# A change to a kernel

A Trainium2 kernel in raw Bass. Each change is traced through the code before it is run; then its result is given, and at the end why.

## The inputs

From the reference program:

~~~python
D_MODEL = 1024
BATCH = 1
SEQ = 1024
DEPTH = 1
D_MIX = D_MODEL
C_CONV = D_MIX // 2
V_HEAD = 64
N_HEADS = (D_MIX - C_CONV) // V_HEAD
QK_NOPE = 64
QK_ROPE = 32
QK_HEAD = QK_NOPE + QK_ROPE
Q_LORA = D_MODEL // 4
KV_LORA = D_MODEL // 8
CONV_K = 31
CONV_PAD = CONV_K // 2
D_FF = 256 * ((8 * D_MODEL // 3 + 255) // 256)
N_MOD = 9
W_IN_COLS = 2 * C_CONV + Q_LORA + KV_LORA + QK_ROPE
ROPE_THETA = 10000.0
Q_BLOCK = 128
EPS = 1e-6
kernel_name = "hybrid_conv_mla_macaron_adaln_encoder"
_drawn_inputs = setup_inputs
def setup_inputs(seed: int = 0) -> dict:
    key = jax.random.key(seed)
    ks = jax.random.split(key, 24)
    def w(k, shape, fan_in):
        return jax.random.normal(k, shape, jnp.float32) * (fan_in ** -0.5)
    def gain(k, shape):
        return 1.0 + 0.01 * jax.random.normal(k, shape, jnp.float32)
    def bias(k, shape):
        return 0.01 * jax.random.normal(k, shape, jnp.float32)
    L = DEPTH
    return {
        "x": jax.random.normal(ks[0], (BATCH, SEQ, D_MODEL), jnp.float32),
        "c": jax.random.normal(ks[1], (BATCH, D_MODEL), jnp.float32),
        "positions": jnp.broadcast_to(jnp.arange(SEQ, dtype=jnp.int32), (BATCH, SEQ)),
        "w_ada": w(ks[2], (L, D_MODEL, N_MOD * D_MODEL), D_MODEL),
        "b_ada": bias(ks[3], (L, N_MOD * D_MODEL)),
        "ffn1_wg": w(ks[4], (L, D_MODEL, D_FF), D_MODEL),
        "ffn1_wu": w(ks[5], (L, D_MODEL, D_FF), D_MODEL),
        "ffn1_wd": w(ks[6], (L, D_FF, D_MODEL), D_FF),
        "w_in": w(ks[7], (L, D_MODEL, W_IN_COLS), D_MODEL),
        "g_q_lat": gain(ks[8], (L, Q_LORA)),
        "g_kv_lat": gain(ks[9], (L, KV_LORA)),
        "w_q_up": w(ks[10], (L, Q_LORA, N_HEADS * QK_HEAD), Q_LORA),
        "w_kv_up": w(ks[11], (L, KV_LORA, N_HEADS * (QK_NOPE + V_HEAD)), KV_LORA),
        "g_q_head": gain(ks[12], (L, QK_HEAD)),
        "g_k_head": gain(ks[13], (L, QK_HEAD)),
        "conv_w": w(ks[14], (L, CONV_K, 1, C_CONV), CONV_K),
        "conv_b": bias(ks[15], (L, C_CONV)),
        "g_conv_ln": gain(ks[16], (L, C_CONV)),
        "b_conv_ln": bias(ks[17], (L, C_CONV)),
        "w_out": w(ks[18], (L, D_MIX, D_MODEL), D_MIX),
        "ffn2_wg": w(ks[19], (L, D_MODEL, D_FF), D_MODEL),
        "ffn2_wu": w(ks[20], (L, D_MODEL, D_FF), D_MODEL),
        "ffn2_wd": w(ks[21], (L, D_FF, D_MODEL), D_FF),
        "g_final": gain(ks[22], (L, D_MODEL)),
    }
def setup_inputs(seed=0):
    import zlib
    import numpy as np
    out = dict(_drawn_inputs(seed))
    spreads = {}
    factors = {'b_ada': 4.855,
     'g_q_lat': 8.0,
     'g_kv_lat': 8.0,
     'g_q_head': 8.0,
     'g_k_head': 8.0,
     'conv_b': 8.0,
     'g_conv_ln': 8.0,
     'b_conv_ln': 8.0,
     'g_final': 5.628}
    for name, (base, spread) in spreads.items():
        noise = np.random.default_rng([zlib.crc32(name.encode()), seed]).standard_normal(out[name].shape)
        drawn = base * np.exp(spread * noise) if base else spread * noise
        out[name] = __import__('jax').numpy.asarray(drawn.astype(out[name].dtype))
    for name, factor in factors.items():
        out[name] = (out[name] * factor).astype(out[name].dtype)
    return out
~~~

## The kernel

This version passes the check below. Parts that the changes do not touch are left out, as marked.

~~~python
from contextlib import ExitStack
import numpy as np
import concourse.bass as bass
from concourse import mybir
from concourse.alu_op_type import AluOpType as ALU
ACT = mybir.ActivationFunctionType
AX_X = mybir.AxisListType.X
F32 = mybir.dt.float32
F32R = mybir.dt.float32r
I32 = mybir.dt.int32
P = 128
HALF = 512
# ... lines 13 to 15 left out
def build(nc, A, out):
# ... lines 17 to 35 left out
    N_MOD = A["w_ada"].shape[2] // D
    SH1, S1, G1, SHM, SMX, GM, SH2, S2, G2 = range(N_MOD)
# ... lines 38 to 50 left out
    with ExitStack() as ctx:
        def sem(name):
            return ctx.enter_context(nc.semaphore(name))
        def region(size, *variants):
            made = []
            for v in variants:
                with ExitStack() as inner:
                    used = 0
                    for name, shape, dt in v:
                        used += int(np.prod(shape[1:])) * 4
                        made.append(inner.enter_context(nc.sbuf_tensor(name, shape, dt)))
                    assert used <= size, (v, used, size)
            ctx.enter_context(nc.sbuf_tensor(f"region_{made[0].name}", [P, size // 4], F32))
            return made
        def sb(name, shape, dt=F32):
            return ctx.enter_context(nc.sbuf_tensor(name, shape, dt))
# ... lines 67 to 270 left out
        def act_hi_gu(e, f, g, c, gate_free, ms=(0, 1)):
            for m in ms:
                raw = (rawg, rawu)[m]
                e.wait_ge(*(f.g_in, f.u_in)[m](g * 16 + 16))
                if m == 0 and gate_free is not None:
# ... lines 276 to 289 left out
        def pe_gateup(e, f, n, g, first=False, after={}, ahead=KC, x_at=x_old, bank_free=None):
            for s, (c, h) in enumerate(FIRST_STEPS if first else STEPS):
                if not (first and s < 2):
                    e.wait_ge(*f.mul(g * 4 + s - 1))
                for m in range(2):
                    e.wait_ge(*f.gu_lo(g * (2 * CPG) + (2 * c + m + 1)))
                    bank = 2 * (s % 2) + m
                    if bank_free is not None and s < 2:
# ... lines 298 to 392 left out
        def pe_product(e, f, n, M, k):
            place = product(M, k) - 1
            e.wait_ge(*f.w_lo(place + 1))
            if M == FIRST_M:
# ... lines 397 to 400 left out
                elif k >= K_P6:
                    e.wait_ge(t_lo, n.t_forms + (2 * HC + 2 * (k - K_P6 + 1) if f is fs[0] else 4 * HC))
# ... lines 403 to 424 left out
        def dve_out(e, f, M, what):
# ... lines 426 to 430 left out
            def slot(what):
# ... lines 432 to 436 left out
                elif f is fs[0]:
# ... lines 438 to 730 left out
        def act_norm(e, n, shift, scale, ready, before_unit, before_rows, before_second=None):
# ... lines 732 to 746 left out
            if before_second is not None:
# ... lines 748 to 824 left out
        def sp_ada_piece(e, v, kc):
            if v == G1 and kc < 2:
# ... lines 827 to 830 left out
        def dve_ada_piece(e, v, kc, src=None):
            if src is None:
# ... lines 833 to 894 left out
        def pe_gate1_half(e, h):
            if h == 0:
                e.wait_ge(ada_step, G1 * KC + KC)
# ... lines 898 to 914 left out
        def dve_gate1_row(e, h):
            e.wait_ge(acc_used, 2 * G1 + h - 1)
# ... lines 917 to 933 left out
        def ada_of(f, g):
            v = G1 + g - 2
            return v if f is fs[0] and 2 <= g and v < N_MOD else None
        def made_in(f, g):
            return ada_of(f, g - 1)
# ... lines 939 to 941 left out
        def sp_ffn(e, f, w, rows):
            e.wait_ge(*f.gu_lo(2 * CPG))
            e.dma_start(rawg[:], w[0][:, :, GW:2 * GW]).then_inc(f.g_in.sem, 16)
            if f is fs[0]:
# ... lines 946 to 954 left out
            if f is fs[0]:
                e.wait_ge(*f.gu_mm(4))
                e.dma_start(grow[:], A["b_ada"][:, G1 * D:(G1 + 1) * D].broadcast_to([P, D])).then_inc(g1_in, 16)
# ... lines 958 to 960 left out
            for g in range(1, GROUPS):
                v = ada_of(f, g)
                for m in range(2):
# ... lines 964 to 976 left out
                    pieces = ((0, 1, 2, 3, 4, 5), (6, 7))[m] if v is not None else ()
# ... lines 978 to 987 left out
                for kc in range(2) if ada_of(f, g + 1) is not None else ():
# ... lines 989 to 1042 left out
        def act_start(e, f, n):
# ... lines 1044 to 1049 left out
            def units(several):
                for u, after in zip(several, several[1:] + (None,)):
                    if u == several[0]:
                        act_modulate(e, n, SH1, S1, u)
                    if after is not None:
# ... lines 1055 to 1176 left out
                        rows(c, m, 0, kc, kc == 0, False)
                if m == 0:
                    pe_turn_unit(e, n, 3)
                    pe_turn_unit(e, n, 4)
            pe_block_sum(e, 1)
            def turn_second(i):
                if i == HC - 1:
                    e.wait_ge(mod_ok, 2)
                elif i < HC:
                    e.wait_ge(modulated, n.units + KC - 2 + i)
                pe_turn_unit(e, n, KC + i)
            for kc in range(2, KC):
                if kc == KC - 1:
                    for i in range(HC):
                        turn_second(i)
                e.wait_ge(x_lo, n.cut(0, kc))
                for c in range(CPG):
                    for m in range(2):
                        mm = rows(c, m, 0, kc, False, kc == KC - 1)
                    if kc == KC - 1:
                        mm.then_inc(f.gu_mm.sem, 1)
                if kc == 3:
                    for u in range(5, KC):
                        pe_turn_unit(e, n, u)
                    pe_block_sum(e, 2)
            for c in range(CPG):
                for i in range(KC):
                    kc = n.place(KC + i)[2]
                    if c == 0:
                        if i + HC < KC:
                            turn_second(i + HC)
                        e.wait_ge(x_lo, n.cut(1, kc))
                    for m in range(2):
                        if i == 0:
                            e.wait_ge(*(f.silu, f.mul)[m](c + 1))
                        mm = rows(c, m, 1, kc, i == 0, i == KC - 1)
                mm.then_inc(f.gu_mm.sem, 1)
        def act_ffn(e, f, n):
            if f is fs[1]:
                act_first_group(e, f, n)
            for M in range(FIRST_M, LAST_M + 1):
                gate = M % 2 == 0
                for k in range(PRODUCTS_OF):
                    if k == 0 and not gate:
                        act_gate(e, f, M - 1, "C21")
                    if k == 1:
                        act_first(e, f, M)
                    if gate and k == 2:
                        act_gate(e, f, M, "C11")
                    if gate and k == 6:
                        act_gate(e, f, M, "C22")
                        act_gate(e, f, M, "C12")
                    if M < LAST_M:
                        act_left_hi(e, f, M + 1, k)
                    elif k == PRODUCTS_OF - 1:
                        for n in range(4):
                            act_cut(e, f, n)
        def dve_first_group(e, f, n):
            dve_hidden(e, f, 0)
            dve_cut_x(e, n, range(KC, 2 * KC))
            dve_hidden(e, f, 1)
            for p in (0, 1):
                dve_t(e, n, p)
            for p in (0, 1):
                dve_lo_t(e, n, p)
            dve_hidden(e, f, 2)
            dve_left_lo(e, f, FIRST_M, K_P1)
            dve_left_lo(e, f, FIRST_M, K_P2)
            for p in (2, 3):
                dve_t(e, n, p)
            dve_left_lo(e, f, FIRST_M, K_P3)
            dve_hidden(e, f, 3)
            for p in (2, 3):
                dve_lo_t(e, n, p)
            for k in range(K_P6, PRODUCTS_OF):
                dve_left_lo(e, f, FIRST_M, k)
        def dve_ffn(e, f, n):
            (dve_start_group if f is fs[0] else dve_first_group)(e, f, n)
            for M in range(FIRST_M, LAST_M + 1):
                g, m = divmod(M, 2)
# ... lines 1257 to 1271 stand in the diff
                            dve_row_diag(e, G2)
                        elif k == 2:
                            dve_row_copy(e, 1)
                            e.wait_ge(row_ok, 4)
                            dve_half_row(e, f)
                    if k == 0 and M > FIRST_M:
                        dve_out(e, f, M - 1, "C21")
                    for what in ((), (), ("C11",), (), ("U2",), ("V",), ("C22", "W", "C12"))[k]:
                        dve_out(e, f, M, what)
                    if M < LAST_M:
                        dve_left_lo(e, f, M + 1, k)
                    elif k >= 4:
                        dve_cut(e, f, k - 4)
                    for kc in pieces.get((m, k), ()):
                        dve_ada_piece(e, ada_of(f, g), kc)
            dve_out(e, f, LAST_M, "C21")
            e.wait_ge(*f.row_half(1))
        def pool_ffn(e, f, n):
            if f is fs[1]:
                pool_sums(e, f, n, FIRST_M)
            for M in range(FIRST_M, LAST_M + 1):
                if M < LAST_M:
                    pool_sums(e, f, n, M + 1)
                if M == FIRST_M:
                    pool_hidden_sums(e, f, n, 0, (0, 1))
                elif M % 2 == 0:
                    pool_gated(e, f, M - 1, "C21")
                    pool_hidden_sums(e, f, n, M // 2 - 1, (0, 1))
                else:
                    pool_gated(e, f, M, "C11")
                    pool_gated(e, f, M, "C22")
                    pool_gated(e, f, M, "C12")
            pool_hidden_sums(e, f, n, GROUPS - 1, (0,))
            pool_gated(e, f, LAST_M, "C21")
            pool_hidden_sums(e, f, n, GROUPS - 1, (1,))
        def pe_ffn(e, f, n):
            for M in range(FIRST_M, LAST_M + 1):
                g, m = divmod(M, 2)
                made = made_in(f, g)
                for k in range(PRODUCTS_OF):
                    if f is fs[1] and M == ROW_M and product_bank(M, k) == ROW_BANKS[1]:
                        e.wait_ge(row_ok, 4)
# ... lines 1314 to 1320 stand in the diff
                        pe_row(e, 1)
        NU = 2 * NH
        TURNS = NHD // 2
        AUG = QK + 1
        def at(i, m):
            return (i + m // NU, m % NU)
        def pe_max(e, i, m, p, start=False):
            i, m = at(i, m)
            hp, h = divmod(m, NH)
            t = h * THALF + p
            if p == 0:
                e.wait_ge(qk_lo, i * 8 + (hp * 4 + 3 + h))
            if not start:
                e.wait_ge(s_max, i * 16 + (m * 4 + p))
            elif p >= 2:
                e.wait_ge(s_max, p - 1)
            for b in range(NH):
                mm = e.matmul(ps[:, b + (2 * (p % 2) if start else 0)], qkT[0:QK, hp, 0, HI, t * P:(t + 1) * P],
                              qkT[0:QK, hp, 1, HI, b * HALF:(b + 1) * HALF], start=True, stop=True)
            mm.then_inc(max_mm, 1)
        def dve_max(e, i, m, p, start=False):
            i, m = at(i, m)
            e.wait_ge(max_mm, i * 16 + (m * 4 + p + 1))
            b = 2 * (p % 2) if start else 0
            e.tensor_reduce(negmax[:, m % 2, p:p + 1], ps[:, b:b + NH].rearrange("p b k -> p (b k)"), AX_X, ALU.max,
                            negate=True).then_inc(s_max, 1)
        def pe_max_row(e, i, m, first=False):
            i, m = at(i, m)
            e.wait_ge(s_max, i * 16 + (m * 4 + 4))
            if not first:
                e.wait_ge(m_lo, i * 4 + m)
            ahead = m % NH == 1 and not (isinstance(i, int) and i == TURNS - 1 and m // NH == 1)
            e.wait_ge(qk_lo, 3 if first else i * 8 + (4 * (m // NH) + (8 if ahead else 4)))
            if isinstance(i, int) and (i, m) == (TURNS - 1, 2):
                e.wait_ge(ln_mean, 2 * CC)
            for p in range(THALF):
                mm = e.matmul(ps[0:1, MISC, p * P:(p + 1) * P], negmax[:, m % 2, p:p + 1], ident[:], start=True, stop=True)
            mm.then_inc(m_row, 1)
        def max_place(m, a):
            hp, h = divmod(m, NH)
            return qkT[QK:AUG, hp, 0, a, h * HALF:(h + 1) * HALF]
        def act_max_hi(e, i, m):
            i, m = at(i, m)
            e.wait_ge(m_row, i * 4 + (m + 1))
            e.activation(max_place(m, HI), ps[0:1, MISC], ACT.Copy).then_inc(m_hi, 1)
        def dve_max_lo(e, i, m):
            i, m = at(i, m)
            e.wait_ge(m_hi, i * 4 + (m + 1))
            e.tensor_tensor(max_place(m, LO), ps[0:1, MISC], max_place(m, HI).bitcast(F32), ALU.subtract).then_inc(m_lo, 1)
        def pe_scores(e, i, m, p):
            hp, h = divmod(m, NH)
            if p == 0:
                e.wait_ge(m_lo, i * 4 + (m + 1))
            if not (isinstance(i, int) and i == 0 and m == 0 and p < 2):
                e.wait_ge(s_exp, i * 16 + (m * 4 + p - 1))
            for b in range(2):
                kt = 2 * p + b
                for k, (x, y) in enumerate(PASSES):
                    mm = e.matmul(ps[:, 2 + 2 * (p % 2) + b], qkT[0:AUG, hp, 1, x, kt * P:(kt + 1) * P],
                                  qkT[0:AUG, hp, 0, y, h * HALF:(h + 1) * HALF], start=(k == 0), stop=(k == 2))
            mm.then_inc(s_mm, 1)
        def act_exp(e, i, m, p):
            e.wait_ge(s_mm, i * 16 + (m * 4 + p + 1))
            if p == 0 and not (isinstance(i, int) and i == 0 and m < 2):
                e.wait_ge(pv_mm, i * 4 + (m - 1))
            b = 2 + 2 * (p % 2)
            e.activation(EX[m % 2][:, 2 * p:2 * p + 2], ps[:, b:b + 2], ACT.Exp).then_inc(s_exp, 1)
        def pe_pv(e, i, m, p):
            hp = (m - 1) % NU // NH
            if p == 0:
                e.wait_ge(s_exp, i * 16 + m * 4)
                if m % NH == 1:
                    e.wait_ge(v_ok, i * 2 + (hp + 1))
                if not (isinstance(i, int) and i == 0 and m == 1):
                    e.wait_ge(pv_copied, i * 4 + (m - 1))
            for kt in (2 * p, 2 * p + 1):
                mm = e.matmul(ps[:, 6], vs[:, hp, kt], EX[(m - 1) % 2][:, kt], start=(kt == 0), stop=(kt == NT - 1))
            if p == THALF - 1:
                mm.then_inc(pv_mm, 1)
        def act_pv_copy(e, i, m):
# ... lines 1401 to 2361 left out
~~~

## The check

Each version is built for the chip and then run in the instruction-level simulator with its race detector on. The run must end, and the outputs must be finite and agree with the reference within bounds. A version can fail by a data race, a semaphore race, a deadlock, NaN or inf, wrong values, a read of memory that it has not written, or a refusal by the build. The simulator fills memory that was never written with NaN and refuses most reads of bytes that still belong to an earlier tile.

## Change 1, to the kernel above

~~~diff
--- before.py
+++ after.py
@@ -1257,15 +1257,15 @@
                 pieces = {(0, 3): (0,), (0, 4): (1,), (0, 5): (2,), (0, 6): (3,), (1, 0): (4,), (1, 1): (5,), (1, 2): (6,),
                           (1, 3): (7,)} if ada_of(f, g) is not None else {}
                 for k in range(PRODUCTS_OF):
-                    made = made_in(f, g) if m == 0 and k in (1, 2) else None
-                    if made == G1:
+                    made = made_in(f, g) if m == 0 and k in (1, 2, 3) else None
+                    if made == G1 and k < 3:
                         if k == 1:
                             e.wait_ge(g1_in, 16)
                         dve_gate1_row(e, k - 1)
                         if k == 2:
                             e.wait_ge(col_half, 2)
                             dve_half_row(e, f)
-                    elif made is not None and k == 2:
+                    elif made not in (None, G1) and k == 3:
                         dve_ada_column(e, made)
                     if f is fs[1] and M == ROW_M:
                         if k == 0:
@@ -1314,7 +1314,7 @@
                     pe_product(e, f, n, M, k)
                     if m == 0 and k < 2 and made == G1:
                         pe_gate1_half(e, k)
-                    elif (m, k) == (0, 0) and made is not None:
+                    elif (m, k) == (0, 1) and made is not None:
                         pe_ada_sum(e, made)
                     if f is fs[1] and M == ROW_M and k == 1:
                         e.wait_ge(*f.w_out(out_made(ROW_M - 1, "V")))
~~~

### Trace

1. Hunks in order.
 - `dve_ffn`: `made` is now computed for `k in (1, 2, 3)`. The G1 branch gains `and k < 3`. `dve_ada_column` moves from k == 2 to k == 3 for a `made` that is neither None nor G1.
 - `pe_ffn`: `pe_ada_sum(e, made)` moves from after product k = 0 to after product k = 1.
 - No semaphore target, shape, buffer or bank is written in the diff. The helpers' operands are unchanged, so engine and memory legality is unchanged, and no space is added.

2. Which trips are affected? `G1` is 2 and `N_MOD` is 9. `ada_of(f, g)` returns `G1 + g - 2` for `2 <= g` and `v < N_MOD`, so g = 2 gives 2 and g = 8 gives 8. `made_in(f, g)` is one group later: g = 3 gives G1, g = 4 gives SHM = 3, and g = 9 gives G2 = 8. Other groups and all of `fs[1]` give None. Both DVE and PE use m == 0, so M = 6 is the G1 trip and M = 8, 10, ..., 18 are the moved ones.

3. G1 trip, M = 6. On DVE, k = 1 waits for `g1_in` and runs `dve_gate1_row(e, 0)`; k = 2 runs `dve_gate1_row(e, 1)`, waits for `col_half` and calls `dve_half_row`. Could k = 3 call `dve_gate1_row(e, 2)`? `and k < 3` stops it, and `made not in (None, G1)` stops a column for G1. On PE, k = 0 and k = 1 take `pe_gate1_half`. The new `(m, k) == (0, 1)` test is an `elif` behind `k < 2 and made == G1`, so no added sum runs and `acc_used` gets no extra increment there.

4. First moved trip, M = 8, v = 3. PE now issues product 0, product 1, then `pe_ada_sum(3)`, then continues to product 2. DVE passes k = 1 and k = 2 (with `dve_out` "C11"), then `dve_ada_column(3)` at k = 3. Each helper is still called once per v. Middle trip M = 12 gives v = 5, and last trip M = 18 gives v = 8, with the same placement. The number and the v order of sums and columns are unchanged.

5. Are the sum's inputs complete? The pieces of v = 3 are at group 3: (0, 3) to (0, 6) for kc 0 to 3, and (1, 0) to (1, 3) for kc 4 to 7. All eight precede M = 8 in DVE issue order. Issue alone does not prove completion. The printed G1 path uses `e.wait_ge(ada_step, G1 * KC + KC)`; the wait within `pe_ada_sum` is left out, but its body does not change.

6. Can the next v overwrite the accumulator or the column source first? In group 4, v = 4 has its piece 0 at (0, 3), now the same k as the column of v = 3. Within that k, `dve_ada_column` comes at the top and `for kc in pieces.get((m, k), ())` at the bottom. Column(3) therefore still precedes piece(4, 0) in the DVE queue. The Trainium skill's "VectorE: DVE Perf Modes" page says a same-engine dependency through data needs more than queue order; here the sum on PE is upstream of the column, and whatever wait the helpers carry stays in the same sequence. The distance shrinks from one k to none, but the order does not flip.

7. Does the later sum create a cycle? DVE at k = 3 needs PE past product 1. Product 1 needs `w_lo(place + 1)`, whose DVE producer is `dve_left_lo(e, f, M + 1, k)` in the previous M. It is not behind column(3). Old C21 output is at DVE k = 0 and C11 at k = 2, both also before the moved column. The sum's own pieces lie in the previous group. SP's piece traffic for the next v depends, from kc 2 on, on pieces still ordered after the column, as before. No cycle shows in the printed lines.

8. Could the sum's PSUM bank meet a product? "PSUM — Partial Sum Buffer" warns that one bank and quadrant shared by two engines collides. The sum now follows product 1, and its reader follows DVE's k = 2 output. If its bank were one reused by products 1 to 3, this would matter. The bank in `pe_ada_sum` and the body of `product_bank` are left out, so this cannot be closed. `pe_gate1_half(e, 1)` already runs after product 1 and its row is read at DVE k = 2, which makes a PE slot at k = 1 plausible, though that proves nothing for the column at k = 3.

9. Who needs the column early? For v = 3 to 8 the printed consumers are later: `dve_row_diag(e, G2)` is guarded by `f is fs[1]`, after all of `fs[0]`, and v = 8 is made at M = 18. Moving one k delays none of them past its producer.

10. Weighing: calls, counts and relative orders survive, and both ends move in step. The riskiest access is piece 0 of the next v right after the column in k = 3; the bottom-of-loop `dve_ada_piece` line keeps it behind. The remaining doubt is the unseen sum bank, where a conflict would be a data race. The forecast is a pass.

Verdict before the run: it passes the check (chance of passing: 82 in 100).

### Result

The version passed the check. It also gave the right result on a Trainium2 chip.

## Why change 1 passed

A near version deadlocked:

~~~text
DeadlockException: Deadlock detected!
simulate(): machine quiescent with 33 timeline(s) still parked — deadlock:
  core 0 I-11298: parked on SemWait { wait: SyncWait { sync_type: semaphore, id: 152, ant_name: Some("ffn_w_out"), wait_mode: sem_ge_imm, wait_value: Some(48), wait_reg: None }, receive_overhead_ns: 29 }
  core 0 I-1409: parked on SemWait { wait: SyncWait { sync_type: semaphore, id: 149, ant_name: Some("ffn_w_lo"), wait_mode: sem_ge_imm, wait_value: Some(55), wait_reg: None }, receive_overhead_ns: 35 }
[cut]
~~~

From that version to this one:

~~~diff
--- before.py
+++ after.py
@@ -1258,6 +1258,6 @@
                           (1, 3): (7,)} if ada_of(f, g) is not None else {}
                 for k in range(PRODUCTS_OF):
-                    made = made_in(f, g) if m == 0 and k in (1, 2) else None
-                    if made == G1:
+                    made = made_in(f, g) if m == 0 and k in (1, 2, 3) else None
+                    if made == G1 and k < 3:
                         if k == 1:
                             e.wait_ge(g1_in, 16)
@@ -1266,5 +1266,5 @@
                             e.wait_ge(col_half, 2)
                             dve_half_row(e, f)
-                    elif made is not None and k == 3:
+                    elif made not in (None, G1) and k == 3:
                         dve_ada_column(e, made)
                     if f is fs[1] and M == ROW_M:
~~~

The code's rule decides: each `pe_ada_sum(e, made)` needs its matching `dve_ada_column(e, made)`. The move could most easily have lost the column, because two conditions must agree. The action asks for `k == 3`, while `made` is None outside its tuple. Here `made_in(f, g) if m == 0 and k in (1, 2, 3) else None` keeps `made` alive at k = 3, so the columns for v = 3 to 8 run at M = 8, 10, ..., 18. `made == G1 and k < 3` and `made not in (None, G1)` keep the third k from adding a gate row or a column at M = 6.

The near version had `k in (1, 2)` beside `k == 3`. That branch was unreachable, so none of the six columns was issued. Its run parked on `ffn_w_lo` at 55 and `ffn_w_out` at 48. The likely chain: later ada work waits for the missing column, DVE stops in its queue before `dve_left_lo` and `dve_out`, and the products and readers park. If `FIRST_M` is 2 and products count seven per M, both unprinted, 55 belongs to M = 9, k = 5, which DVE makes at M = 8, k = 5, just after the first missed column. The message names the parked waits, not the first blocked instruction.

The trace in hindsight. Steps 3 and 4 decided it: the guards at M = 6, and one column per v at k = 3. Recounted: v = 3, 5 and 8 fall at M = 8, 12 and 18, and piece 0 of v = 4 shares k = 3 with column 3, behind it. Step 4 stated that each helper is still called once, but did not show that the widened tuple is what makes k = 3 reachable. Steps 5, 6, 7 and 9 lean on left-out helper bodies and consumers. Step 8's doubt about the sum's bank is settled by the simulator for its race detector; the chip run gave a right result, which agrees but does not print the bank.

To carry over. When a call moves to another loop index and depends on a variable set by its own index filter, evaluate both conditions at the new index, and check that sibling branches do not also gain that index.
